# A change to a kernel

A Trainium2 kernel in Tile. Each change is traced through the code before it is run; then its result is given, and at the end why.

## The inputs

From the reference program:

~~~python
D_MODEL = 2048
BATCH = 1
SEQ = 512
DEPTH = 2
DEC_BATCH = 8
DEC_SEQ = 8
PAST_LEN = 4096
PAGE_SIZE = 128
D_MIX = D_MODEL
POOL_WIDTH = D_MIX // 2
POOL_WINDOWS = (2, 4, 8, 16)
POOL_GROUPS = len(POOL_WINDOWS)
POOL_GROUP_DIM = POOL_WIDTH // POOL_GROUPS
POOL_BUF = max(POOL_WINDOWS) - 1
RET_WIDTH = D_MIX - POOL_WIDTH
RET_HEADS = 4
RET_DK = RET_WIDTH // RET_HEADS
RET_DV = RET_WIDTH // RET_HEADS
RET_CHUNK = 128
ROPE_BASE = 10000.0
PLE_DIM = 256
EPS = 1e-6
SPLITS = (POOL_WIDTH, 2 * POOL_WIDTH, 2 * POOL_WIDTH + RET_HEADS * RET_DK,
          2 * POOL_WIDTH + 2 * RET_HEADS * RET_DK, 2 * POOL_WIDTH + 2 * RET_HEADS * RET_DK + RET_WIDTH)
IN_COLS = 2 * POOL_WIDTH + 2 * RET_HEADS * RET_DK + 2 * RET_WIDTH
kernel_name = "hybrid_pool_retention_decoder_step"
_drawn_inputs = setup_inputs
def setup_inputs(seed: int = 0) -> dict:
    key = jax.random.key(seed)
    ks = jax.random.split(key, 20)
    f32 = jnp.float32
    nrm = lambda k, shape, s: jax.random.normal(k, shape, f32) * s
    return {
        "x_prompt": nrm(ks[0], (BATCH, SEQ, D_MODEL), 1.0),
        "x_sample": nrm(ks[1], (DEC_BATCH, DEC_SEQ, D_MODEL), 1.0),
        "state_ret": nrm(ks[2], (DEPTH, DEC_BATCH, RET_HEADS, RET_DK, RET_DV), 0.5),
        "state_pool": nrm(ks[3], (DEPTH, DEC_BATCH, POOL_BUF, POOL_WIDTH), 1.0),
        "p_prompt": nrm(ks[4], (DEPTH, BATCH, SEQ, PLE_DIM), 1.0),
        "p_sample": nrm(ks[5], (DEPTH, DEC_BATCH, DEC_SEQ, PLE_DIM), 1.0),
        "w_in": nrm(ks[6], (DEPTH, D_MODEL, IN_COLS), D_MODEL ** -0.5),
        "w_pool": nrm(ks[7], (DEPTH, POOL_GROUPS, POOL_GROUP_DIM, POOL_GROUP_DIM), POOL_GROUP_DIM ** -0.5),
        "pool_scale": 1.0 + nrm(ks[8], (DEPTH, POOL_WIDTH), 0.02),
        "w_out": nrm(ks[9], (DEPTH, D_MIX, D_MODEL), D_MIX ** -0.5),
        "pre_g": 1.0 + nrm(ks[10], (DEPTH, D_MODEL), 0.02),
        "post_g": 1.0 + nrm(ks[11], (DEPTH, D_MODEL), 0.02),
        "w_ple": nrm(ks[12], (DEPTH, PLE_DIM, D_MODEL), PLE_DIM ** -0.5),
        "ple_g": 1.0 + nrm(ks[13], (DEPTH, D_MODEL), 0.02),
        "w_ple_gate": nrm(ks[14], (DEPTH, D_MODEL, D_MODEL), D_MODEL ** -0.5),
        "b_ple_gate": nrm(ks[15], (DEPTH, D_MODEL), 0.02),
    }
def setup_inputs(seed=0):
    import zlib
    import numpy as np
    out = dict(_drawn_inputs(seed))
    spreads = {}
    factors = {'pool_scale': 12.669, 'post_g': 7.836, 'ple_g': 15.225, 'b_ple_gate': 8.0}
    for name, (base, spread) in spreads.items():
        noise = np.random.default_rng([zlib.crc32(name.encode()), seed]).standard_normal(out[name].shape)
        drawn = base * np.exp(spread * noise) if base else spread * noise
        out[name] = __import__('jax').numpy.asarray(drawn.astype(out[name].dtype))
    for name, factor in factors.items():
        out[name] = (out[name] * factor).astype(out[name].dtype)
    return out
~~~

## The kernel

This version passes the check below. Parts that the changes do not touch are left out, as marked.

~~~python
from contextlib import ExitStack
import concourse.bass as bass
import concourse.tile as tile
from concourse import mybir
from concourse._compat import with_exitstack
F32 = mybir.dt.float32
F32R = mybir.dt.float32r
I32 = mybir.dt.int32
AF = mybir.ActivationFunctionType
ALU = mybir.AluOpType
PSUM = bass.MemoryType.PSUM
P = 128
L = 2
KT = 16
NP = 512
NB = 8
NS = 8
NT = NP + NB * NS
HN = NT // 2
NH = 4
DK = 256
WINDOWS = (2, 4, 8, 16)
BUF = 15
SEG = BUF + NS
EW = BUF + NP + NB * SEG
EPS = 1e-6
HB = 32
def half(ap, h):
    return ap[:, h * HN:(h + 1) * HN]
@with_exitstack
def decoder_kernel(ctx: ExitStack, tc: tile.TileContext, a, decay8):
    nc = tc.nc
    sb = ctx.enter_context(tc.tile_pool(name="sb", bufs=1))
    ps = ctx.enter_context(tc.tile_pool(name="ps", bufs=2, space=PSUM))
    BUFS = {"raw": 2, "wh": 4, "wl": 4, "S": 4, "long": 5, "tmp": 6, "d": 5, "part": 4, "x": 4, "u": 6, "g": 2, "smp": 2, "es": 2}
    def buf(tag, shape=(P, NT), dt=F32):
        return sb.tile(list(shape), dt, tag=tag, name=tag, bufs=BUFS.get(tag, 1))
    def slot(i, shape=(P, NT), dt=F32):
        return sb.tile(list(shape), dt, tag=f"m{i}", name=f"m{i}", bufs=1)
    class Ring:
        def __init__(self, first, n):
            self.first, self.n, self.i = first, n, 0
        def tile(self, shape=(P, NT), dt=F32):
            t = slot(self.first + self.i, shape, dt)
            self.i = (self.i + 1) % self.n
            return t
    def tmp():
        return buf("tmp")
    def load_const(name, shape):
        t = sb.tile(shape, F32, name="c_" + name)
        nc.sync.dma_start(out=t, in_=a[name])
        return t
    ones = sb.tile([P, P], F32, name="ones")
    nc.vector.memset(ones, 1.0)
    def dram(name, n=KT):
        return [tc.dram_tile([P, NT], F32, name=f"{name}{i}") for i in range(n)]
    x_dram, m_dram = dram("x"), [dram(f"m{l}") for l in range(L)]
    ple_dram = [dram(f"ple{l}") for l in range(L)]
    gate_dram = [dram(f"gate{l}") for l in range(L)]
    proj_dram = [dram(f"proj{l}", 48) for l in range(L)]
    def split(hi, lo, src, scale=None):
        if scale is None:
            nc.scalar.copy(hi, src)
            nc.vector.tensor_tensor(out=lo, in0=src, in1=hi.bitcast(F32), op=ALU.subtract)
        else:
            nc.scalar.activation(hi, src, AF.Copy, scale=scale)
            nc.vector.scalar_tensor_tensor(
                out=lo, in0=src, scalar=scale, in1=hi.bitcast(F32), op0=ALU.mult, op1=ALU.subtract
            )
    def load_weights(src):
        raw = buf("raw", (P, 16, P))
        nc.sync.dma_start(out=raw, in_=src)
        return raw
    def split_part(src):
        hi = buf("wh", (P, 4, P), F32R)
        lo = buf("wl", (P, 4, P), F32R)
        split(hi, lo, src)
        return hi, lo
    def split_weights(raw, first, n):
        parts = [split_part(raw[:, c:c + 4]) for c in range(first, first + n, 4)]
        return [(parts[k // 4][0][:, k % 4], parts[k // 4][1][:, k % 4]) for k in range(n)]
    def mm3(out, wh, wl, xh, xl, start, stop, **kw):
        nc.tensor.matmul(out, wh, xh, start=start, stop=False, **kw)
        nc.tensor.matmul(out, wh, xl, start=False, stop=False, **kw)
        nc.tensor.matmul(out, wl, xh, start=False, stop=stop, **kw)
    def acc_tile():
        return ps.tile([P, 512], F32, tag="acc", name="acc", bufs=4)
    def mix_tile():
        return ps.tile([P, 512], F32, tag="po", name="po", bufs=2)
    def bank(shape):
        return ps.tile(list(shape), F32, tag="pb", name="pb", bufs=2)
    def gemm(w, xs, new=acc_tile):
        acc = [new()[:, :HN] for _ in range(2)]
        n = len(w)
        for i, ((wh, wl), (xh, xl)) in enumerate(zip(w, xs)):
            for passno, (u, v) in enumerate(((wh, xh), (wh, xl), (wl, xh))):
                for h in range(2):
                    nc.tensor.matmul(
                        acc[h], u, v[:, h * HN:(h + 1) * HN],
                        start=(i == 0 and passno == 0), stop=(i == n - 1 and passno == 2),
                    )
        return acc
    def operand_set():
        return {n: [] for n in ("b11", "t1", "t2", "t3", "t4", "b21", "b22")}
    def operands(xs, pairs=range(4), ops=None):
        ops = operand_set() if ops is None else ops
        for j in pairs:
            x1, x2 = xs(2 * j), xs(2 * j + 1)
            b11, b12 = x1[:, :HN], x1[:, HN:]
            b21, b22 = x2[:, :HN], x2[:, HN:]
            o = slot(j, (P, 2, HN), F32R)
            split(o[:, 0], o[:, 1], b11)
            ops["b11"].append((o[:, 0], o[:, 1]))
            t12 = tmp()
            nc.vector.tensor_tensor(out=t12[:, :HN], in0=b12, in1=b11, op=ALU.subtract)
            nc.vector.tensor_tensor(out=t12[:, HN:], in0=b22, in1=t12[:, :HN], op=ALU.subtract)
            t34 = tmp()
            nc.vector.tensor_tensor(out=t34[:, :HN], in0=b22, in1=b12, op=ALU.subtract)
            nc.vector.tensor_tensor(out=t34[:, HN:], in0=b21, in1=t12[:, HN:], op=ALU.subtract)
            for base, src, n1, n2 in ((4, t12, "t1", "t2"), (12, t34, "t3", "t4"), (20, x2, "b21", "b22")):
                hi, lo = slot(base + 2 * j, (P, NT), F32R), slot(base + 2 * j + 1, (P, NT), F32R)
                split(hi, lo, src)
                ops[n1].append((hi[:, :HN], lo[:, :HN]))
                ops[n2].append((hi[:, HN:], lo[:, HN:]))
        return ops
    def unit(raw, ops, d0, d1, first):
        a11, a12, a21, a22 = (raw[:, 4 * i:4 * i + 4] for i in range(4))
        def combine(x, y, op, eng):
            s = buf("S", (P, 4, P))
            eng.tensor_tensor(out=s, in0=x, in1=y, op=op)
            return s
        def product(out, w, xs, start):
            wh, wl = split_part(w)
            for j, (xh, xl) in enumerate(xs):
                mm3(out, wh[:, j], wl[:, j], xh, xl, start and j == 0, j == 3, skip_group_check=True)
        def put(dst, src):
            if first:
                nc.scalar.copy(dst, src)
            else:
                nc.vector.tensor_tensor(out=dst, in0=dst, in1=src, op=ALU.add)
        def add(dst, src):
            nc.vector.tensor_tensor(out=dst, in0=dst, in1=src, op=ALU.add)
        p, q = acc_tile()[:, :HN], acc_tile()[:, :HN]
        c11, c12, c21, c22 = d0[:, :HN], d0[:, HN:], d1[:, :HN], d1[:, HN:]
        s1 = combine(a21, a22, ALU.add, nc.gpsimd)
        product(p, a11, ops["b11"], True)
        put(c11, p)
        yield
        product(q, s1, ops["t1"], True)
        s2 = combine(s1, a11, ALU.subtract, nc.vector)
        s4 = combine(a12, s2, ALU.subtract, nc.vector)
        product(p, s2, ops["t2"], False)
        put(c12, p)
        s3 = combine(a11, a21, ALU.subtract, nc.gpsimd)
        r = bank((P, HN))
        product(r, a12, ops["b21"], True)
        add(c11, r)
        product(p, s3, ops["t3"], False)
        put(c22, p)
        add(c22, q)
        yield
        product(p, a22, ops["t4"], False)
        put(c21, p)
        product(q, s4, ops["b22"], False)
        add(c12, q)
    def run_units(units):
        prev = None
        for u in units:
            next(u)
            if prev:
                next(prev, None)
            next(u)
            prev = u
        next(prev, None)
    def bcast_sum(src):
        t = [mix_tile()[:, :HN] for _ in range(2)]
        for h in range(2):
            nc.tensor.matmul(t[h], ones, half(src, h), start=True, stop=True)
        return t
    def rsqrt(out, sums, n):
        v, t = tmp(), tmp()
        for h in range(2):
            nc.vector.tensor_scalar(half(v, h), sums[h], 1.0 / n, EPS, op0=ALU.mult, op1=ALU.add)
        nc.vector.tensor_scalar(out.bitcast(I32), v.bitcast(I32), 1, None, op0=ALU.logical_shift_right)
        nc.vector.tensor_scalar(out.bitcast(I32), out.bitcast(I32), -1.0, float(0x5F3759DF), op0=ALU.mult, op1=ALU.add)
        for _ in range(3):
            nc.vector.scalar_tensor_tensor(out=t, in0=out, scalar=-0.5, in1=out, op0=ALU.mult, op1=ALU.mult)
            nc.vector.tensor_tensor(out=t, in0=t, in1=v, op=ALU.mult)
            nc.vector.scalar_tensor_tensor(out=out, in0=t, scalar=1.5, in1=out, op0=ALU.add, op1=ALU.mult)
    def square(out, src):
        if isinstance(src, list):
            for h in range(2):
                nc.scalar.activation(half(out, h), src[h], AF.Square)
        else:
            nc.scalar.activation(out, src, AF.Square)
    def square_into(acc, src, first):
        if first:
            square(acc, src)
        else:
            sq = tmp()
            square(sq, src)
            nc.gpsimd.tensor_tensor(out=acc, in0=acc, in1=sq, op=ALU.add)
    vec = {n: load_const(n, [P, L, KT]) for n in ("pre_g", "post_g", "ple_g", "b_gate")}
    vec["pool_scale"] = load_const("pool_scale", [P, L, 8])
    consts = {}
    def load_tables():
        consts["ident"] = load_const("ident", [P, P])
        consts["kdec"] = load_const("kdec", [P, NH, 4])
        consts["qdec_s"] = load_const("qdec_s", [P, NH, NS])
        consts["kdec_s"] = load_const("kdec_s", [P, NH, NS])
        consts["mask_s"] = load_const("mask_s", [64, NH, 64])
        consts["invcnt"] = load_const("invcnt", [P, 4, 16])
    def retention_state(l, h, s0_ring, qrep, kst, vst, po_s):
        for b in range(NB):
            bg, r = divmod(b, 4)
            rows = slice(32 * r, 32 * r + 32)
            s0 = s0_ring.tile((P, 2, DK))
# ... lines 218 to 221 left out
            for dt in range(2):
                nc.tensor.matmul(sp[:, dt], kst[rows, bg, dt * P:(dt + 1) * P], vst[rows, bg], start=True, stop=True)
            nc.vector.scalar_tensor_tensor(out=s0, in0=s0, scalar=decay8[h], in1=sp, op0=ALU.mult, op1=ALU.add)
            nc.sync.dma_start(out=a["new_ret_s"][l, b, h].rearrange("(t p) e -> p t e", p=P), in_=s0)
    pairs = []
    for h in range(NH):
        pairs += [8 + h, 12 + h, 16 + h, 20 + h]
    groups = (3, 2, 1, 0)
    for g in groups:
        pairs += [g, 4 + g]
    def in_first(l, raws):
        ss = buf("long") if l == 0 else stats["ss"]
        def xs(k):
            t = buf("x")
            nc.sync.dma_start(out=t, in_=a["x"][:, k] if l == 0 else x_dram[k])
            if l == 0:
                square_into(ss, t, k == 0)
            nc.scalar.activation(t, t, AF.Copy, scale=vec["pre_g"][:, l, k:k + 1])
            return t
        def rest():
            r2 = []
            for k in range(8, KT):
                t = buf("x")
                nc.sync.dma_start(out=t, in_=a["x"][:, k] if l == 0 else x_dram[k])
                if l == 0:
                    square_into(ss, t, False)
                i = 28 + 2 * (k - 8)
                hi, lo = slot(i, (P, NT), F32R), slot(i + 1, (P, NT), F32R)
                split(hi, lo, t, scale=vec["pre_g"][:, l, k:k + 1])
                r2.append((hi, lo))
            rB = buf("long")
            rsqrt(rB, bcast_sum(ss), KT * P)
            cos, sin = buf("long"), buf("long")
            nc.sync.dma_start(out=cos, in_=a["cos"])
            nc.sync.dma_start(out=sin, in_=a["sin"])
            nc.vector.tensor_tensor(out=cos, in0=cos, in1=rB, op=ALU.mult)
            nc.vector.tensor_tensor(out=sin, in0=sin, in1=rB, op=ALU.mult)
            return r2, rB, cos, sin
        ops = operands(xs)
        out = []
        keys = [("in1", p) for p in pairs] + [("in2", p) for p in pairs[:2]]
        def step(i, pr):
            fetch(l, raws, keys[i:i + 2])
            d = buf("d"), buf("d")
            yield from unit(raws.pop(("in1", pr)), ops, d[0], d[1], True)
            fetch(l, raws, keys[i + 2:i + 3])
            for c in range(2):
                nc.sync.dma_start(out=proj_dram[l][2 * pr + c], in_=d[c])
            if i == 3 and l == 0:
                load_tables()
            if i == 15:
                out.append(rest())
        run_units(step(i, pr) for i, pr in enumerate(pairs))
        return out[0]
    def fetch(l, raws, keys):
        for key in keys:
            if key not in raws:
                src = {"in1": "w_in1", "in2": "w_in2", "out": "w_out", "gate": "w_gate"}[key[0]]
                ap = a[src][l]
                for i in key[1:]:
                    ap = ap[i]
                raws[key] = load_weights(ap)
    def in_phase(l, raws, r2, rB, cos, sin):
        b_ring, st_ring, rot_ring, s0_ring = Ring(0, 12), Ring(12, 4), Ring(16, 8), Ring(24, 4)
        def columns(pr):
            keys = [("in2", p) for p in pairs] + [("out", 0, 0), ("out", 0, 1)]
            i = keys.index(("in2", pr))
            raw = raws.pop(("in2", pr))
            for c in range(2):
                t = buf("part")
                nc.sync.dma_start(out=t, in_=proj_dram[l][2 * pr + c])
                w = split_weights(raw, 8 * c, 8)
                if c == 1:
                    fetch(l, raws, keys[i + 1:i + 3])
                acc = gemm(w, r2)
                for h in range(2):
                    nc.vector.tensor_tensor(out=half(t, h), in0=acc[h], in1=half(t, h), op=ALU.add)
                yield t
        def rotary(pr):
            x = [rot_ring.tile() for _ in range(2)]
            u = [buf("d") for _ in range(2)]
            for i, t in enumerate(columns(pr)):
                nc.vector.tensor_tensor(out=x[i], in0=t, in1=cos, op=ALU.mult)
                nc.vector.tensor_tensor(out=u[i], in0=t, in1=sin, op=ALU.mult)
            nc.gpsimd.tensor_tensor(out=x[0], in0=x[0], in1=u[1], op=ALU.subtract)
            nc.gpsimd.tensor_tensor(out=x[1], in0=x[1], in1=u[0], op=ALU.add)
            return x
        def silu_gates(pr):
            for t in columns(pr):
                g, sg = buf("g"), buf("d")
                nc.vector.tensor_tensor(out=g, in0=t, in1=rB, op=ALU.mult)
                nc.scalar.activation(sg, g, AF.Sigmoid)
                nc.gpsimd.tensor_tensor(out=g, in0=g, in1=sg, op=ALU.mult)
                yield g
        def split_prompt(x):
            out = []
            for t in x:
                hi, lo = b_ring.tile((P, NP), F32R), b_ring.tile((P, NP), F32R)
                split(hi, lo, t[:, :NP])
                out.append((hi, lo))
            return out
        def by_batch(t):
            return t.rearrange("p d (b t) -> p (d b) t", t=NS)
        def sample_part(x, name, h):
            t = buf("smp", (P, 2, 64))
            for d in range(2):
                nc.vector.tensor_tensor(
                    out=t[:, d].rearrange("p (b t) -> p b t", t=NS), in0=x[d][:, NP:].rearrange("p (b t) -> p b t", t=NS),
                    in1=consts[name][:, h].unsqueeze(1).broadcast_to([P, NB, NS]), op=ALU.mult,
                )
            return t
# ... lines 333 to 349 left out
        def token_major(x, scale=None):
            out = []
            for j2 in range(2):
                tp = bank((P, 2, DK))
                for j in range(2):
                    for dt in range(2):
                        c = (2 * j2 + j) * P
                        nc.tensor.transpose(tp[:, j, dt * P:(dt + 1) * P], x[dt][:, c:c + P], consts["ident"])
                hi, lo = b_ring.tile((P, 2, DK), F32R), b_ring.tile((P, 2, DK), F32R)
                if scale is None:
                    split(hi, lo, tp)
                else:
                    for j in range(2):
                        jj = 2 * j2 + j
                        split(hi[:, j], lo[:, j], tp[:, j], scale=scale[:, jj:jj + 1])
                out += [(hi[:, j], lo[:, j]) for j in range(2)]
            return out
        def head(h):
# ... lines 368 to 381 left out
            v = [rot_ring.tile() for _ in range(2)]
# ... lines 383 to 395 left out
            for j in range(4):
# ... lines 397 to 405 left out
                sth, stl = st_ring.tile((P, NP), F32R), st_ring.tile((P, NP), F32R)
# ... lines 407 to 410 left out
            o = [rot_ring.tile() for _ in range(2)]
# ... lines 412 to 428 left out
            for e in range(2):
                for bg in range(2):
                    nc.tensor.transpose(pot[:, e, bg], osb[:, bg, e * P:(e + 1) * P], ident)
            for e in range(2):
                os = o[e][:, NP:].rearrange("p (b t) -> p b t", t=NS)
                new = pot[:, e].rearrange("p g (b r t) -> p (g b) r t", r=4, t=NS)[:, :, 0]
                nc.vector.tensor_tensor(out=os, in0=os, in1=new, op=ALU.add)
            sq, sq2 = tmp(), tmp()
            nc.scalar.activation(sq, o[0], AF.Square)
            nc.scalar.activation(sq2, o[1], AF.Square)
            nc.gpsimd.tensor_tensor(out=sq, in0=sq, in1=sq2, op=ALU.add)
            ro = tmp()
            rsqrt(ro, bcast_sum(sq), DK)
            for e in range(2):
                nc.vector.tensor_tensor(out=o[e], in0=o[e], in1=ro, op=ALU.mult)
            kt = token_major(k, scale=consts["kdec"][:, h])
            sf = bank((P, 2, DK))
            for dt in range(2):
                for j in range(4):
                    mm3(sf[:, dt], kt[j][0][:, dt * P:(dt + 1) * P], kt[j][1][:, dt * P:(dt + 1) * P],
                        vt[j][0], vt[j][1], j == 0, j == 3)
            so = s0_ring.tile((P, 2, DK))
# ... lines 451 to 455 left out
        def pool_group(g):
            w = WINDOWS[g]
            npool = buf("np", (P, 2, 9, BUF))
            wraw = buf("u", (P, 2, DK))
            nc.sync.dma_start(out=wraw, in_=a["w_pool"][l, g])
            es = buf("u", (P, 2, NB, SEG))
            nc.sync.dma_start(out=es, in_=a["state_pool"][l, :, 2 * g:2 * g + 2])
            wh, wl = buf("u", (P, 2, DK), F32R), buf("u", (P, 2, DK), F32R)
            split(wh, wl, wraw)
            xs = []
            for i, t in enumerate(columns(g)):
                e = buf("d", (P, BUF + NP))
                nc.vector.memset(e[:, :BUF], 0.0)
                nc.vector.tensor_tensor(out=e[:, BUF:], in0=t[:, :NP], in1=rB[:, :NP], op=ALU.mult)
                nc.vector.tensor_tensor(
                    out=es[:, i, :, BUF:], in0=t[:, NP:].rearrange("p (b s) -> p b s", s=NS),
                    in1=rB[:, NP:].rearrange("p (b s) -> p b s", s=NS), op=ALU.mult,
                )
                nc.scalar.copy(npool[:, i, 0], e[:, NP:NP + BUF])
                nc.scalar.copy(npool[:, i, 1:], es[:, i, :, NS:])
                s, ss, sh = e, es[:, i], 1
                while sh < w:
                    n = tmp()[:, :BUF + NP]
                    m = buf("es", (P, NB, SEG))
                    lo = 2 * sh - 1
                    nc.gpsimd.tensor_tensor(out=n[:, lo:], in0=s[:, lo:], in1=s[:, sh - 1:BUF + NP - sh], op=ALU.add)
                    nc.gpsimd.tensor_tensor(out=m[:, :, lo:], in0=ss[:, :, lo:], in1=ss[:, :, sh - 1:SEG - sh], op=ALU.add)
                    s, ss, sh = n, m, 2 * sh
                p = tmp()
                nc.vector.tensor_tensor(out=p[:, :16], in0=s[:, BUF:BUF + 16], in1=consts["invcnt"][:, g], op=ALU.mult)
                nc.vector.tensor_tensor(out=p[:, :16], in0=p[:, :16], in1=e[:, BUF:BUF + 16], op=ALU.subtract)
                nc.vector.scalar_tensor_tensor(
                    out=p[:, 16:NP], in0=s[:, BUF + 16:], scalar=1.0 / w, in1=e[:, BUF + 16:], op0=ALU.mult, op1=ALU.subtract
                )
                nc.vector.scalar_tensor_tensor(
                    out=p[:, NP:].rearrange("p (b s) -> p b s", s=NS), in0=ss[:, :, BUF:], scalar=1.0 / w,
                    in1=es[:, i, :, BUF:], op0=ALU.mult, op1=ALU.subtract,
                )
                hi, lo = buf("u", (P, NT), F32R), buf("u", (P, NT), F32R)
                split(hi, lo, p)
                xs.append((hi, lo))
            nc.sync.dma_start(out=a["new_pool"][l, :, 2 * g:2 * g + 2], in_=npool)
            for c, gate in enumerate(silu_gates(4 + g)):
                acc = gemm([(wh[:, i, c * P:(c + 1) * P], wl[:, i, c * P:(c + 1) * P]) for i in range(2)], xs, mix_tile)
                kt = 2 * g + c
                y = buf("d")
                for i in range(2):
                    nc.vector.scalar_tensor_tensor(
                        out=half(y, i), in0=acc[i], scalar=vec["pool_scale"][:, l, kt:kt + 1], in1=half(gate, i),
                        op0=ALU.mult, op1=ALU.mult,
                    )
                nc.sync.dma_start(out=m_dram[l][kt], in_=y)
        for h in range(NH):
            head(h)
        out_ops = operand_set()
        for j, g in enumerate(groups):
            pool_group(g)
            operands(mix_loader(l, 8), [j], out_ops)
        return out_ops
    def mix_loader(l, first):
        def xs(k):
            t = buf("x")
            nc.sync.dma_start(out=t, in_=m_dram[l][first + k])
            return t
        return xs
    def out_phase(l, raws, ops_out):
        mo = [None] * KT
        ssm = buf("long")
        keys = [("out", g, p) for g in range(2) for p in range(8)]
        ops = {0: ops_out}
        def out_step(n, g, p):
            cts = (2 * p, 2 * p + 1)
            if g not in ops:
                ops[g] = operands(mix_loader(l, 0))
            fetch(l, raws, keys[n:n + 2])
            if g == 0:
                for ct in cts:
                    mo[ct] = slot(28 + ct)
            yield from unit(raws.pop(keys[n]), ops[g], mo[cts[0]], mo[cts[1]], g == 0)
            fetch(l, raws, keys[n + 2:n + 3])
            if g:
                for ct in cts:
                    square_into(ssm, mo[ct], ct == 0)
        run_units(out_step(n, *key[1:]) for n, key in enumerate(keys))
        rM = buf("long")
        rsqrt(rM, bcast_sum(ssm), KT * P)
        pp = []
        for k in range(2):
            t = buf("x")
            nc.sync.dma_start(out=t, in_=a["p"][l, :, k])
            hi, lo = buf("d", (P, NT), F32R), buf("d", (P, NT), F32R)
            split(hi, lo, t)
            pp.append((hi, lo))
        ssp = buf("long")
        for c8 in range(2):
            raw = load_weights(a["w_ple"][l, :, c8 * 8:(c8 + 1) * 8].rearrange("p c k n -> p (c k) n"))
            w = split_weights(raw, 0, 16)
            for c in range(8):
                ct = c8 * 8 + c
                acc = gemm(w[2 * c:2 * c + 2], pp)
                t = tmp()
                for i in range(2):
                    nc.scalar.activation(half(t, i), acc[i], AF.Copy, scale=vec["ple_g"][:, l, ct:ct + 1])
                square_into(ssp, acc, ct == 0)
                nc.sync.dma_start(out=ple_dram[l][ct], in_=t)
        def residual(first):
            def xs(k):
                kt = first + k
                m = mo[kt]
                xr = buf("x")
                nc.sync.dma_start(out=xr, in_=a["x"][:, kt] if l == 0 else x_dram[kt])
                nc.vector.scalar_tensor_tensor(
                    out=m, in0=m, scalar=vec["post_g"][:, l, kt:kt + 1], in1=rM, op0=ALU.mult, op1=ALU.mult
                )
                nc.gpsimd.tensor_tensor(out=m, in0=m, in1=xr, op=ALU.add)
                return m
            return xs
        if l < L - 1:
            stats["ss"] = buf("long")
        rP = buf("long")
        keys = [("gate", g, p) for g in range(2) for p in range(8)]
        after = [("in1", p) for p in pairs[:2]] if l < L - 1 else []
        gate_ops = {}
        def gate_step(n, g, p):
            cts = (2 * p, 2 * p + 1)
            if g not in gate_ops:
                gate_ops[g] = operands(residual(8 * g))
            fetch(l, raws, keys[n:n + 2])
            d = [buf("part" if g else "d") for ct in cts]
            if g:
                for ct, t in zip(cts, d):
                    nc.sync.dma_start(out=t, in_=gate_dram[l][ct])
            yield from unit(raws.pop(keys[n]), gate_ops[g], d[0], d[1], g == 0)
            if n + 2 < len(keys):
                fetch(l, raws, keys[n + 2:n + 3])
            else:
                fetch(l + 1, raws, after[n + 2 - len(keys):n + 3 - len(keys)])
            for ct, t in zip(cts, d):
                if g:
                    gated(ct, t)
                else:
                    nc.sync.dma_start(out=gate_dram[l][ct], in_=t)
            if n == 1:
                rsqrt(rP, bcast_sum(ssp), KT * P)
        def gated(ct, t):
            nc.scalar.activation(t, t, AF.Sigmoid, bias=vec["b_gate"][:, l, ct:ct + 1])
            pl = buf("x")
            nc.sync.dma_start(out=pl, in_=ple_dram[l][ct])
            nc.vector.tensor_tensor(out=pl, in0=pl, in1=rP, op=ALU.mult)
            nc.vector.tensor_tensor(out=pl, in0=pl, in1=t, op=ALU.mult)
            nc.gpsimd.tensor_tensor(out=mo[ct], in0=mo[ct], in1=pl, op=ALU.add)
            if l == L - 1:
                nc.sync.dma_start(out=a["y"][:, ct], in_=mo[ct])
            else:
                nc.sync.dma_start(out=x_dram[ct], in_=mo[ct])
                square_into(stats["ss"], mo[ct], ct == 0)
        run_units(gate_step(n, *key[1:]) for n, key in enumerate(keys))
    stats = {}
    raws = {("in1", p): load_weights(a["w_in1"][0, p]) for p in pairs[:1]}
    for l in range(L):
        state = in_first(l, raws)
        ops = in_phase(l, raws, *state)
        out_phase(l, raws, ops)
def _tables(np):
    f = np.float32
    half = DK // 2
    inv = (10000.0 ** (-(np.arange(half, dtype=f) / f(half))).astype(np.float64)).astype(f)
    pos = np.concatenate([np.arange(NP), 4096 + np.tile(np.arange(NS), NB)]).astype(f)
    ang = (inv[:, None] * pos[None, :]).astype(np.float64)
    lg = np.log(f(1.0) - f(2.0) ** (f(-5.0) - np.arange(NH, dtype=f))).astype(np.float64)
    sc = DK ** -0.5
    p = np.arange(P)
    d = (np.arange(640) - P)[None, :] - p[:, None]
    mask = np.where(d[:, None] >= 0, np.exp(np.maximum(d, 0)[:, None] * lg[None, :, None]) * sc, 0.0)
    tok = np.arange(64)
    t, b = tok % NS, tok // NS
    ds = t[None, :] - t[:, None]
    ok = (b[None, :] == b[:, None]) & (ds >= 0)
    mask_s = np.where(ok[:, None], np.exp(np.maximum(ds, 0)[:, None] * lg[None, :, None]) * sc, 0.0)
    kdec = np.exp((NP - 1 - (p[:, None, None] + P * np.arange(4)[None, None, :])) * lg[None, :, None]) * sc
    ones = np.ones((P, 1, 1))
    qdec_s = ones * np.exp((t[:NS] + 1)[None, :] * lg[:, None])[None]
    kdec_s = ones * (np.exp((NS - 1 - t[:NS])[None, :] * lg[:, None]) * sc)[None]
    w = np.array(WINDOWS)
    invcnt = ones * (1.0 / np.minimum(np.arange(16)[None, :] + 1, w[:, None]))[None]
    tables = {
        "cos": np.cos(ang), "sin": np.sin(ang), "ident": np.eye(P),
        "kdec": kdec, "qdec_s": qdec_s, "kdec_s": kdec_s,
        "mask_s": mask_s, "mask_p": mask, "invcnt": invcnt,
    }
    return {k: np.ascontiguousarray(v.astype(f)) for k, v in tables.items()}, [float(np.exp(NS * g)) for g in lg]
def kernel(x_prompt, x_sample, state_ret, state_pool, p_prompt, p_sample, w_in, w_pool, pool_scale, w_out,
# ... lines 648 to 651 left out
    def cols(w):
        l, k, c = w.shape
        return np.asarray(w).reshape(l, k // P, P, c // P, P).transpose(0, 3, 2, 1, 4)
    def strassen(w):
        l, k, c = w.shape
        w = np.asarray(w).reshape(l, k // (8 * P), 4, 2, P, c // (2 * P), 2, P)
        return w.transpose(0, 1, 5, 4, 6, 3, 2, 7).reshape(l, k // (8 * P), c // (2 * P), P, 16, P)
    def per_channel(v):
        return np.asarray(v).reshape(L, -1, P).transpose(2, 0, 1)
    arrays, decay8 = _tables(np)
    x = np.concatenate([np.asarray(x_prompt).reshape(NP, -1), np.asarray(x_sample).reshape(NB * NS, -1)])
    p = np.concatenate([np.asarray(p_prompt).reshape(L, NP, -1), np.asarray(p_sample).reshape(L, NB * NS, -1)], axis=1)
    sp = np.asarray(state_pool).reshape(L, NB, BUF, 8, P).transpose(0, 4, 3, 1, 2)
    sp = np.concatenate([sp, np.zeros(sp.shape[:-1] + (NS,), sp.dtype)], axis=-1)
    arrays.update(
        x=x.T.reshape(KT, P, NT).transpose(1, 0, 2),
        p=p.transpose(0, 2, 1).reshape(L, 2, P, NT).transpose(0, 2, 1, 3),
        state_ret=np.asarray(state_ret),
        state_pool=sp.reshape(L, P, 8, NB * SEG),
        w_in1=strassen(w_in)[:, 0],
        w_in2=np.asarray(w_in).reshape(L, 2, 8, P, 24, 2, P)[:, 1].transpose(0, 3, 2, 4, 1, 5).reshape(L, 24, P, 16, P),
        w_out=strassen(w_out)[:, ::-1], w_gate=strassen(w_ple_gate),
        w_ple=cols(w_ple).transpose(0, 2, 1, 3, 4),
        w_pool=np.asarray(w_pool).reshape(L, 4, 2, P, DK).transpose(0, 1, 3, 2, 4),
        pre_g=per_channel(pre_g), post_g=per_channel(post_g), ple_g=per_channel(ple_g),
        b_gate=per_channel(b_ple_gate), pool_scale=per_channel(pool_scale),
    )
# ... lines 679 to 683 left out
    aps = {k: nc.dram_tensor("in_" + k, v.shape, mybir.dt.from_np(v.dtype), kind="ExternalInput").ap() for k, v in arrays.items()}
    aps.update({k: nc.dram_tensor("out_" + k, s, F32, kind="ExternalOutput").ap() for k, s in outs.items()})
# ... lines 686 to 699 left out
~~~

## The check

Each version is built for the chip and then run in the instruction-level simulator with its race detector on. The run must end, and the outputs must be finite and agree with the reference within bounds. A version can fail by a data race, a semaphore race, a deadlock, NaN or inf, wrong values, a read of memory that it has not written, or a refusal by the build. The simulator fills memory that was never written with NaN and refuses most reads of bytes that still belong to an earlier tile. Tile gives a tile its slot at its first write; tiles of one tag take their slots in the order in which the code first writes them, while other ready work may be reordered; a deadlock over slots is found when the kernel is built. The race detector takes semaphore waits and drains, with what follows from them, as order. Queue order serves between TensorE's matmuls and transposes, except in the row-tile case below; on another engine it does not order a compute instruction's write after an earlier compute instruction's read, whatever the distance. It also counts as data races, when nothing orders them, two engines on one PSUM bank and 32-partition quadrant, reads included; two matmuls from different row tiles of one tiling mode into one bank and quadrant; and two Pool instructions in which different Q7 cores both read or both write the same 16 partitions, the cores being counted from each operand's start partition. A wait on an engine's compute instruction covers its earlier compute instructions. Most reads of SBUF or PSUM bytes last written under another tensor's name are refused, padding included.

## Change 1, to the kernel above

~~~diff
--- before.py
+++ after.py
@@ -1,4 +1,4 @@
-from contextlib import ExitStack
+from contextlib import ExitStack, nullcontext
 import concourse.bass as bass
 import concourse.tile as tile
 from concourse import mybir
@@ -17,6 +17,7 @@
 NS = 8
 NT = NP + NB * NS
 HN = NT // 2
+QN = NT // 4
 NH = 4
 DK = 256
 WINDOWS = (2, 4, 8, 16)
@@ -32,7 +33,7 @@
     nc = tc.nc
     sb = ctx.enter_context(tc.tile_pool(name="sb", bufs=1))
     ps = ctx.enter_context(tc.tile_pool(name="ps", bufs=2, space=PSUM))
-    BUFS = {"raw": 2, "wh": 4, "wl": 4, "S": 4, "long": 5, "tmp": 6, "d": 5, "part": 4, "x": 4, "u": 6, "g": 2, "smp": 2, "es": 2}
+    BUFS = {"raw": 2, "wh": 4, "wl": 4, "S": 3, "long": 5, "tmp": 5, "d": 5, "part": 4, "x": 4, "u": 6, "g": 2, "smp": 2, "es": 2}
     def buf(tag, shape=(P, NT), dt=F32):
         return sb.tile(list(shape), dt, tag=tag, name=tag, bufs=BUFS.get(tag, 1))
     def slot(i, shape=(P, NT), dt=F32):
@@ -50,8 +51,12 @@
         t = sb.tile(shape, F32, name="c_" + name)
         nc.sync.dma_start(out=t, in_=a[name])
         return t
-    ones = sb.tile([P, P], F32, name="ones")
+    ones = sb.tile([P, 32], F32, name="ones")
     nc.vector.memset(ones, 1.0)
+    pick = sb.tile([P, P], F32, name="pick")
+    nc.vector.memset(pick, 0.0)
+    for q in range(4):
+        nc.vector.memset(pick[32 * q:32 * q + 1], 1.0)
     def dram(name, n=KT):
         return [tc.dram_tile([P, NT], F32, name=f"{name}{i}") for i in range(n)]
     x_dram, m_dram = dram("x"), [dram(f"m{l}") for l in range(L)]
@@ -61,10 +66,10 @@
     def split(hi, lo, src, scale=None):
         if scale is None:
             nc.scalar.copy(hi, src)
-            nc.vector.tensor_tensor(out=lo, in0=src, in1=hi.bitcast(F32), op=ALU.subtract)
+            return nc.vector.tensor_tensor(out=lo, in0=src, in1=hi.bitcast(F32), op=ALU.subtract)
         else:
             nc.scalar.activation(hi, src, AF.Copy, scale=scale)
-            nc.vector.scalar_tensor_tensor(
+            return nc.vector.scalar_tensor_tensor(
                 out=lo, in0=src, scalar=scale, in1=hi.bitcast(F32), op0=ALU.mult, op1=ALU.subtract
             )
     def load_weights(src):
@@ -102,24 +107,32 @@
         return acc
     def operand_set():
         return {n: [] for n in ("b11", "t1", "t2", "t3", "t4", "b21", "b22")}
-    def operands(xs, pairs=range(4), ops=None):
+    def order(ops):
+        return tc.issue_after(ops["tail"].ins) if "tail" in ops else nullcontext()
+    def own_slots(j):
+        return [(lambda dims, i=i: slot(i, dims, F32R)) for i in (j, 4 + 2 * j, 5 + 2 * j, 12 + 2 * j, 13 + 2 * j, 20 + 2 * j, 21 + 2 * j)]
+    def spare_slots():
+        return [(lambda dims, tag=tag: buf(tag, dims, F32R)) for tag in ["part"] + 6 * ["u"]]
+    def operands(xs, pairs=range(4), ops=None, tag="d", slots=own_slots):
         ops = operand_set() if ops is None else ops
         for j in pairs:
-            x1, x2 = xs(2 * j), xs(2 * j + 1)
+            new = iter(slots(j))
+            with order(ops):
+                x1, x2 = xs(2 * j), xs(2 * j + 1)
             b11, b12 = x1[:, :HN], x1[:, HN:]
             b21, b22 = x2[:, :HN], x2[:, HN:]
-            o = slot(j, (P, 2, HN), F32R)
+            o = next(new)((P, 2, HN))
             split(o[:, 0], o[:, 1], b11)
             ops["b11"].append((o[:, 0], o[:, 1]))
-            t12 = tmp()
+            t12 = buf(tag)
             nc.vector.tensor_tensor(out=t12[:, :HN], in0=b12, in1=b11, op=ALU.subtract)
             nc.vector.tensor_tensor(out=t12[:, HN:], in0=b22, in1=t12[:, :HN], op=ALU.subtract)
-            t34 = tmp()
+            t34 = buf(tag)
             nc.vector.tensor_tensor(out=t34[:, :HN], in0=b22, in1=b12, op=ALU.subtract)
-            nc.vector.tensor_tensor(out=t34[:, HN:], in0=b21, in1=t12[:, HN:], op=ALU.subtract)
-            for base, src, n1, n2 in ((4, t12, "t1", "t2"), (12, t34, "t3", "t4"), (20, x2, "b21", "b22")):
-                hi, lo = slot(base + 2 * j, (P, NT), F32R), slot(base + 2 * j + 1, (P, NT), F32R)
-                split(hi, lo, src)
+            ops["tail"] = nc.vector.tensor_tensor(out=t34[:, HN:], in0=b21, in1=t12[:, HN:], op=ALU.subtract)
+            for src, n1, n2 in ((t12, "t1", "t2"), (t34, "t3", "t4"), (x2, "b21", "b22")):
+                hi, lo = next(new)((P, NT)), next(new)((P, NT))
+                ops["last"] = split(hi, lo, src)
                 ops[n1].append((hi[:, :HN], lo[:, :HN]))
                 ops[n2].append((hi[:, HN:], lo[:, HN:]))
         return ops
@@ -139,7 +152,7 @@
             else:
                 nc.vector.tensor_tensor(out=dst, in0=dst, in1=src, op=ALU.add)
         def add(dst, src):
-            nc.vector.tensor_tensor(out=dst, in0=dst, in1=src, op=ALU.add)
+            return nc.vector.tensor_tensor(out=dst, in0=dst, in1=src, op=ALU.add)
         p, q = acc_tile()[:, :HN], acc_tile()[:, :HN]
         c11, c12, c21, c22 = d0[:, :HN], d0[:, HN:], d1[:, :HN], d1[:, HN:]
         s1 = combine(a21, a22, ALU.add, nc.gpsimd)
@@ -162,7 +175,7 @@
         product(p, a22, ops["t4"], False)
         put(c21, p)
         product(q, s4, ops["b22"], False)
-        add(c12, q)
+        ops["tail"] = add(c12, q)
     def run_units(units):
         prev = None
         for u in units:
@@ -172,21 +185,28 @@
             next(u)
             prev = u
         next(prev, None)
-    def bcast_sum(src):
-        t = [mix_tile()[:, :HN] for _ in range(2)]
+    def token_sums(sums, src, start, stop):
+        for q in range(4):
+            nc.tensor.matmul(sums[32 * q:32 * q + 32], ones, src[:, q * QN:(q + 1) * QN], start=start, stop=stop)
+    def rsqrt(out, srcs, n, sums=None):
+        if sums is None:
+            sums = mix_tile()[:, :QN]
+            for i, src in enumerate(srcs):
+                token_sums(sums, src, i == 0, i == len(srcs) - 1)
+        v, t, r = (w[:, i * QN:(i + 1) * QN] for w in (tmp(),) for i in range(3))
+        nc.vector.tensor_scalar(v, sums, 1.0 / n, EPS, op0=ALU.mult, op1=ALU.add)
+        nc.vector.tensor_scalar(r.bitcast(I32), v.bitcast(I32), 1, None, op0=ALU.logical_shift_right)
+        nc.vector.tensor_scalar(r.bitcast(I32), r.bitcast(I32), -1.0, float(0x5F3759DF), op0=ALU.mult, op1=ALU.add)
+        for _ in range(3):
+            nc.vector.scalar_tensor_tensor(out=t, in0=r, scalar=-0.5, in1=r, op0=ALU.mult, op1=ALU.mult)
+            nc.vector.tensor_tensor(out=t, in0=t, in1=v, op=ALU.mult)
+            nc.vector.scalar_tensor_tensor(out=r, in0=t, scalar=1.5, in1=r, op0=ALU.add, op1=ALU.mult)
         for h in range(2):
-            nc.tensor.matmul(t[h], ones, half(src, h), start=True, stop=True)
-        return t
-    def rsqrt(out, sums, n):
-        v, t = tmp(), tmp()
-        for h in range(2):
-            nc.vector.tensor_scalar(half(v, h), sums[h], 1.0 / n, EPS, op0=ALU.mult, op1=ALU.add)
-        nc.vector.tensor_scalar(out.bitcast(I32), v.bitcast(I32), 1, None, op0=ALU.logical_shift_right)
-        nc.vector.tensor_scalar(out.bitcast(I32), out.bitcast(I32), -1.0, float(0x5F3759DF), op0=ALU.mult, op1=ALU.add)
-        for _ in range(3):
-            nc.vector.scalar_tensor_tensor(out=t, in0=out, scalar=-0.5, in1=out, op0=ALU.mult, op1=ALU.mult)
-            nc.vector.tensor_tensor(out=t, in0=t, in1=v, op=ALU.mult)
-            nc.vector.scalar_tensor_tensor(out=out, in0=t, scalar=1.5, in1=out, op0=ALU.add, op1=ALU.mult)
+            rows = mix_tile()[:, :HN]
+            for q in (2 * h, 2 * h + 1):
+                part = slice(32 * q, 32 * q + 32)
+                nc.tensor.matmul(rows[:, (q % 2) * QN:(q % 2 + 1) * QN], pick[part], r[part], start=True, stop=True)
+            nc.scalar.copy(half(out, h), rows)
     def square(out, src):
         if isinstance(src, list):
             for h in range(2):
@@ -229,13 +249,12 @@
     groups = (3, 2, 1, 0)
     for g in groups:
         pairs += [g, 4 + g]
-    def in_first(l, raws):
+    def in_first(l, raws, ops):
         ss = buf("long") if l == 0 else stats["ss"]
         def xs(k):
             t = buf("x")
-            nc.sync.dma_start(out=t, in_=a["x"][:, k] if l == 0 else x_dram[k])
-            if l == 0:
-                square_into(ss, t, k == 0)
+            nc.sync.dma_start(out=t, in_=a["x"][:, k])
+            square_into(ss, t, k == 0)
             nc.scalar.activation(t, t, AF.Copy, scale=vec["pre_g"][:, l, k:k + 1])
             return t
         def rest():
@@ -250,14 +269,15 @@
                 split(hi, lo, t, scale=vec["pre_g"][:, l, k:k + 1])
                 r2.append((hi, lo))
             rB = buf("long")
-            rsqrt(rB, bcast_sum(ss), KT * P)
+            rsqrt(rB, [ss], KT * P)
             cos, sin = buf("long"), buf("long")
             nc.sync.dma_start(out=cos, in_=a["cos"])
             nc.sync.dma_start(out=sin, in_=a["sin"])
             nc.vector.tensor_tensor(out=cos, in0=cos, in1=rB, op=ALU.mult)
             nc.vector.tensor_tensor(out=sin, in0=sin, in1=rB, op=ALU.mult)
             return r2, rB, cos, sin
-        ops = operands(xs)
+        if ops is None:
+            ops = operands(xs)
         out = []
         keys = [("in1", p) for p in pairs] + [("in2", p) for p in pairs[:2]]
         def step(i, pr):
@@ -276,7 +296,7 @@
     def fetch(l, raws, keys):
         for key in keys:
             if key not in raws:
-                src = {"in1": "w_in1", "in2": "w_in2", "out": "w_out", "gate": "w_gate"}[key[0]]
+                src = {"in1": "w_in1", "in2": "w_in2", "out": "w_out", "gate1": "w_gate1", "gate2": "w_gate2"}[key[0]]
                 ap = a[src][l]
                 for i in key[1:]:
                     ap = ap[i]
@@ -308,10 +328,9 @@
             return x
         def silu_gates(pr):
             for t in columns(pr):
-                g, sg = buf("g"), buf("d")
+                g = buf("g")
                 nc.vector.tensor_tensor(out=g, in0=t, in1=rB, op=ALU.mult)
-                nc.scalar.activation(sg, g, AF.Sigmoid)
-                nc.gpsimd.tensor_tensor(out=g, in0=g, in1=sg, op=ALU.mult)
+                nc.scalar.activation(g, g, AF.Silu)
                 yield g
         def split_prompt(x):
             out = []
@@ -436,9 +455,8 @@
             sq, sq2 = tmp(), tmp()
             nc.scalar.activation(sq, o[0], AF.Square)
             nc.scalar.activation(sq2, o[1], AF.Square)
-            nc.gpsimd.tensor_tensor(out=sq, in0=sq, in1=sq2, op=ALU.add)
             ro = tmp()
-            rsqrt(ro, bcast_sum(sq), DK)
+            rsqrt(ro, [sq, sq2], DK)
             for e in range(2):
                 nc.vector.tensor_tensor(out=o[e], in0=o[e], in1=ro, op=ALU.mult)
             kt = token_major(k, scale=consts["kdec"][:, h])
@@ -510,7 +528,7 @@
         out_ops = operand_set()
         for j, g in enumerate(groups):
             pool_group(g)
-            operands(mix_loader(l, 8), [j], out_ops)
+            operands(mix_loader(l, 8), [j], out_ops, tag="part")
         return out_ops
     def mix_loader(l, first):
         def xs(k):
@@ -522,23 +540,29 @@
         mo = [None] * KT
         ssm = buf("long")
         keys = [("out", g, p) for g in range(2) for p in range(8)]
-        ops = {0: ops_out}
+        ops = {0: ops_out, 1: operand_set()}
         def out_step(n, g, p):
             cts = (2 * p, 2 * p + 1)
-            if g not in ops:
-                ops[g] = operands(mix_loader(l, 0))
             fetch(l, raws, keys[n:n + 2])
             if g == 0:
                 for ct in cts:
                     mo[ct] = slot(28 + ct)
             yield from unit(raws.pop(keys[n]), ops[g], mo[cts[0]], mo[cts[1]], g == 0)
             fetch(l, raws, keys[n + 2:n + 3])
+            if g == 0 and 3 <= p < 7:
+                j = p - 4
+                with order(ops[0]):
+                    operands(mix_loader(l, 0), [j + 1], ops[1], slots=(lambda _: spare_slots()) if j < 0 else lambda _: own_slots(j))
             if g:
                 for ct in cts:
-                    square_into(ssm, mo[ct], ct == 0)
+                    if ct < KT - 2:
+                        square_into(ssm, mo[ct], ct == 0)
         run_units(out_step(n, *key[1:]) for n, key in enumerate(keys))
         rM = buf("long")
-        rsqrt(rM, bcast_sum(ssm), KT * P)
+        last = [tmp() for _ in range(2)]
+        for i, t in enumerate(last):
+            square(t, mo[KT - 2 + i])
+        rsqrt(rM, [ssm] + last, KT * P)
         pp = []
         for k in range(2):
             t = buf("x")
@@ -546,17 +570,18 @@
             hi, lo = buf("d", (P, NT), F32R), buf("d", (P, NT), F32R)
             split(hi, lo, t)
             pp.append((hi, lo))
-        ssp = buf("long")
+        sums = mix_tile()[:, :QN]
         for c8 in range(2):
             raw = load_weights(a["w_ple"][l, :, c8 * 8:(c8 + 1) * 8].rearrange("p c k n -> p (c k) n"))
             w = split_weights(raw, 0, 16)
             for c in range(8):
                 ct = c8 * 8 + c
                 acc = gemm(w[2 * c:2 * c + 2], pp)
-                t = tmp()
+                t, sq = buf("part"), tmp()
+                square(sq, acc)
                 for i in range(2):
-                    nc.scalar.activation(half(t, i), acc[i], AF.Copy, scale=vec["ple_g"][:, l, ct:ct + 1])
-                square_into(ssp, acc, ct == 0)
+                    nc.scalar.copy(half(t, i), acc[i])
+                token_sums(sums, sq, ct == 0, ct == KT - 1)
                 nc.sync.dma_start(out=ple_dram[l][ct], in_=t)
         def residual(first):
             def xs(k):
@@ -567,41 +592,19 @@
                 nc.vector.scalar_tensor_tensor(
                     out=m, in0=m, scalar=vec["post_g"][:, l, kt:kt + 1], in1=rM, op0=ALU.mult, op1=ALU.mult
                 )
-                nc.gpsimd.tensor_tensor(out=m, in0=m, in1=xr, op=ALU.add)
+                nc.vector.tensor_tensor(out=m, in0=m, in1=xr, op=ALU.add)
                 return m
             return xs
         if l < L - 1:
             stats["ss"] = buf("long")
         rP = buf("long")
-        keys = [("gate", g, p) for g in range(2) for p in range(8)]
-        after = [("in1", p) for p in pairs[:2]] if l < L - 1 else []
-        gate_ops = {}
-        def gate_step(n, g, p):
-            cts = (2 * p, 2 * p + 1)
-            if g not in gate_ops:
-                gate_ops[g] = operands(residual(8 * g))
-            fetch(l, raws, keys[n:n + 2])
-            d = [buf("part" if g else "d") for ct in cts]
-            if g:
-                for ct, t in zip(cts, d):
-                    nc.sync.dma_start(out=t, in_=gate_dram[l][ct])
-            yield from unit(raws.pop(keys[n]), gate_ops[g], d[0], d[1], g == 0)
-            if n + 2 < len(keys):
-                fetch(l, raws, keys[n + 2:n + 3])
-            else:
-                fetch(l + 1, raws, after[n + 2 - len(keys):n + 3 - len(keys)])
-            for ct, t in zip(cts, d):
-                if g:
-                    gated(ct, t)
-                else:
-                    nc.sync.dma_start(out=gate_dram[l][ct], in_=t)
-            if n == 1:
-                rsqrt(rP, bcast_sum(ssp), KT * P)
         def gated(ct, t):
             nc.scalar.activation(t, t, AF.Sigmoid, bias=vec["b_gate"][:, l, ct:ct + 1])
             pl = buf("x")
             nc.sync.dma_start(out=pl, in_=ple_dram[l][ct])
-            nc.vector.tensor_tensor(out=pl, in0=pl, in1=rP, op=ALU.mult)
+            nc.vector.scalar_tensor_tensor(
+                out=pl, in0=pl, scalar=vec["ple_g"][:, l, ct:ct + 1], in1=rP, op0=ALU.mult, op1=ALU.mult
+            )
             nc.vector.tensor_tensor(out=pl, in0=pl, in1=t, op=ALU.mult)
             nc.gpsimd.tensor_tensor(out=mo[ct], in0=mo[ct], in1=pl, op=ALU.add)
             if l == L - 1:
@@ -609,13 +612,59 @@
             else:
                 nc.sync.dma_start(out=x_dram[ct], in_=mo[ct])
                 square_into(stats["ss"], mo[ct], ct == 0)
-        run_units(gate_step(n, *key[1:]) for n, key in enumerate(keys))
+        keys = [("gate1", p) for p in range(8)] + [("gate2", p) for p in range(8)]
+        if l < L - 1:
+            keys += [("in1", p) for p in pairs[:2]]
+        def fetch_gate(n, m):
+            for i in range(n, min(m, len(keys))):
+                fetch(l if i < 16 else l + 1, raws, keys[i:i + 1])
+        gate_ops = operands(residual(0), tag="u")
+        def gate_step(p):
+            fetch_gate(p, p + 2)
+            d = [buf("d") for _ in range(2)]
+            yield from unit(raws.pop(("gate1", p)), gate_ops, d[0], d[1], True)
+            fetch_gate(p + 2, p + 3)
+            for c in range(2):
+                nc.sync.dma_start(out=gate_dram[l][2 * p + c], in_=d[c])
+            if p == 0:
+                rsqrt(rP, None, KT * P, sums)
+            if p < 4:
+                hi, lo = (buf("u" if p < 3 else "g", (P, NT), F32R) for _ in range(2))
+            else:
+                hi, lo = (slot(m, (P, NT), F32R) for m in ((3, 10), (11, 18), (19, 26), (27, 2))[p - 4])
+            with order(gate_ops):
+                split(hi, lo, x2(p))
+            g2.append((hi, lo))
+        x2, g2 = residual(8), []
+        run_units(gate_step(p) for p in range(8))
+        def next_xs(k):
+            t = buf("x")
+            nc.scalar.activation(t, mo[k], AF.Copy, scale=vec["pre_g"][:, l + 1, k:k + 1])
+            return t
+        next_ops = operand_set() if l < L - 1 else None
+        for p in range(8):
+            raw = raws.pop(("gate2", p))
+            for c in range(2):
+                ct = 2 * p + c
+                t = buf("part")
+                nc.sync.dma_start(out=t, in_=gate_dram[l][ct])
+                w = split_weights(raw, 8 * c, 8)
+                if c == 1:
+                    fetch_gate(p + 9, p + 11)
+                acc = gemm(w, g2)
+                for h in range(2):
+                    nc.vector.tensor_tensor(out=half(t, h), in0=acc[h], in1=half(t, h), op=ALU.add)
+                gated(ct, t)
+            if l < L - 1 and p >= 4:
+                operands(next_xs, [p - 4], next_ops)
+        return next_ops
     stats = {}
     raws = {("in1", p): load_weights(a["w_in1"][0, p]) for p in pairs[:1]}
+    ops = None
     for l in range(L):
-        state = in_first(l, raws)
+        state = in_first(l, raws, ops)
         ops = in_phase(l, raws, *state)
-        out_phase(l, raws, ops)
+        ops = out_phase(l, raws, ops)
 def _tables(np):
     f = np.float32
     half = DK // 2
@@ -656,6 +705,10 @@
         l, k, c = w.shape
         w = np.asarray(w).reshape(l, k // (8 * P), 4, 2, P, c // (2 * P), 2, P)
         return w.transpose(0, 1, 5, 4, 6, 3, 2, 7).reshape(l, k // (8 * P), c // (2 * P), P, 16, P)
+    def second_half(w):
+        l, k, c = w.shape
+        w = np.asarray(w).reshape(l, 2, 8, P, c // (2 * P), 2, P)[:, 1]
+        return w.transpose(0, 3, 2, 4, 1, 5).reshape(l, c // (2 * P), P, 16, P)
     def per_channel(v):
         return np.asarray(v).reshape(L, -1, P).transpose(2, 0, 1)
     arrays, decay8 = _tables(np)
@@ -669,8 +722,8 @@
         state_ret=np.asarray(state_ret),
         state_pool=sp.reshape(L, P, 8, NB * SEG),
         w_in1=strassen(w_in)[:, 0],
-        w_in2=np.asarray(w_in).reshape(L, 2, 8, P, 24, 2, P)[:, 1].transpose(0, 3, 2, 4, 1, 5).reshape(L, 24, P, 16, P),
-        w_out=strassen(w_out)[:, ::-1], w_gate=strassen(w_ple_gate),
+        w_in2=second_half(w_in),
+        w_out=strassen(w_out)[:, ::-1], w_gate1=strassen(w_ple_gate)[:, 0], w_gate2=second_half(w_ple_gate),
         w_ple=cols(w_ple).transpose(0, 2, 1, 3, 4),
         w_pool=np.asarray(w_pool).reshape(L, 4, 2, P, DK).transpose(0, 1, 3, 2, 4),
         pre_g=per_channel(pre_g), post_g=per_channel(post_g), ple_g=per_channel(ple_g),
~~~

### Trace

1. The diff, hunk by hunk.
- Imports `nullcontext`; adds `QN = 144`.
- `BUFS`: "S" 4→3, "tmp" 6→5.
- `ones` becomes [128,32]; new `pick` [128,128], zero except rows 0, 32, 64, 96.
- `split` and `add` return their instruction; `unit` stores `ops["tail"]`.
- `operands`: `order` (issue_after), `own_slots`, `spare_slots` ("part" + 6 "u"); t12/t34 move to a chosen tag.
- `bcast_sum` replaced by `token_sums` and a new `rsqrt`, both on PSUM tag "po" (2 bufs).
- `in_first` takes `ops`; `fetch` gains gate1/gate2.
- `silu_gates` uses `AF.Silu` in place.
- `head`: `rsqrt(ro, [sq, sq2], DK)`.
- `in_phase`: operands with tag "part".
- `out_phase`: g=1 operands built during g=0; `last` squares; PLE sums in a long-lived "po" tile; `ple_g` moves into `gated`; gate split into Strassen half and plain half; `next_ops`.
- Host: `second_half`, `w_gate1`, `w_gate2`.

2. `token_sums`. `matmul(sums[32q:32q+32], ones, src[:, q*144:(q+1)*144])`: K=128, M=32, N=144. The output sits in quadrant q of one bank. These are four column tiles with the same rows. The Trainium skill, "PSUM — Partial Sum Buffer", states that a first matmul clears bits only over the bank's quadrants it writes, and that different column tiles may share a bank. So q=1's `start=True` leaves q=0's bits alone, and the second source (`sq2`, start False) adds. In the PLE loop ct=0 starts, ct=1..15 add, and the interleaved `gemm` writes "acc" tiles. All 128 partitions × 144 columns are written before `tensor_scalar(v, sums, ...)` reads them.

3. Newton part. `v, t, r` are columns 0:144, 144:288, 288:432 of one `tmp` tile. `r` is first written by the shift from `v`, and `t` is written before it is read. All operands start at partition 0.

4. The broadcast in `rsqrt`. For h=0, `rows = mix_tile()[:, :HN]` is one [128,512] fp32 tile, one bank.
- q=0: `pick[0:32]`, `r[0:32]` → `rows[:, 0:144]`, all 128 partitions.
- q=1: `pick[32:64]`, `r[32:64]` → `rows[:, 144:288]`, all 128 partitions.
- For h=1, q=2 uses rows 64:96 and q=3 uses rows 96:128, into one new `rows` tile.

The values are right in principle: row 32q of `pick` is one, so each output partition gets `r[32q, :]`, and `start=True` on q=1 clears bits but not q=0's data.

Are the two matmuls ordered? The Trainium skill, "TensorE: Matmul & The Clock Gate", states that the row tile follows the start partition of `lhsT`/`rhs`, and that K=32 matmuls at partitions 32i run concurrently. So q=0 is row tile 0 and q=1 is row tile 32, both in the 32×128 mode. Both write all four quadrants of the same bank. The PSUM page states that different row tiles may not access one bank at once, that software must synchronise them, and that the collision was measured even with few columns.

Between the two lines there is no instruction. For their inputs both depend only on the last VectorE write of `r` and on the `pick` memsets; their output columns are disjoint, so no data dependence joins them. Tile gives two TensorE instructions queue order only. The check says queue order does not serve across row tiles and counts exactly this pair as a data race. The pair exists in every `rsqrt` call, the first being `rsqrt(rB, [ss], KT * P)` in `rest()` at layer 0, i=15.

`retention_state` also uses `rows = slice(32 * r, ...)`; the line that makes `sp` is left out. It lies inside the per-`b` loop, and both printed matmuls of one trip use the same rows, so the printed lines show no such pair there.

5. "po" slots, since a build deadlock would come first. In a plain `rsqrt`: `sums` takes slot A, `rows` h=0 slot B, `rows` h=1 needs A, released after `tensor_scalar(v, sums...)`. For `rP`: `sums` is held from the PLE loop to `gate_step(0)`. Units use "acc" and "pb" only. `rM`'s `rows` tiles are written earlier and freed by `nc.scalar.copy`. `rows` h=0 takes the other slot, and h=1 takes `sums`' slot after the read. Any "po" use in `head` is in left-out lines.

6. "S" at 3. Unit n writes s1, s2, s4, s3. s3 is the fourth and needs s1's slot; s1's readers are the split for q and `s2 = combine(s1, a11)`, both earlier. The next unit's s1 takes s2's slot; s2 is read by s4 and its own split, both before. The next s2 takes s3's slot, s3 being read by its own split before; the next s4 takes s4's slot, and `run_units` emits `product(q, s4, ...)` of the previous unit before it. The cycle does not close.

7. "tmp" at 5. In `head`: sq, sq2, ro, w is 4 printed tiles. For `rM`: `last` ×2 plus w is 3. In `pool_group` with w=16: four `n`, then `p` is the fifth, reading only the last `n`.

8. Moved tags. `in_phase` "part": t12, t34 die after their splits. "d" in `in_first`: 2 per pair before the units. `out_step` p=3 takes `spare_slots`: one "part" and six "u", whose earlier holders (pool_group(0)'s `xs`, `wh`, `wl`) are finished. These live until g=1 ends; PLE's "part" tiles come later.

9. `out_step` p=4,5,6 call `own_slots(0)`, `(1)`, `(2)`: m0, m4, m5, m12, m13, m20, m21 and so on. `ops[0]` holds these and units p=5,6,7 still read them, so the new writes must wait for unit 7's matmuls. The pending t12/t34 fill "d": 2 from p=3 (freed), then 6 more against 5 slots, and "x" holds x2 of each pending pair: p=4 keeps x2, p=5 keeps x2, p=6 needs two of the 4 slots, x1 slots being freed except by the pending b11 split. That chain can stall, but g=0 units use neither "d" nor "x", so unit 7 completes provided Tile may reorder ready work past the stalled splits, as the check states. `order` adds only edges to earlier tails. A deadlock here is possible, not shown.

10. `gate_step` p=4..6 writes m3, m10, m11, m18, m19, m26, held by `gate_ops` pair 3 until unit 7 ends; the same reordering argument applies. "u": t12/t34 ×4 cycle through 6 slots, then g2 takes six. `next_ops` uses pair j=p-4 slots: j=0 at p=4 is free of g2; j=2 needs m2 and j=3 needs m3, m10…, held by g2 until gate2 p=7's `gemm`. j=2 is emitted after p=6 and waits for p=7. It holds two "x" and two "d"; p=7's `gated` needs "x" tiles later in tag order, with two slots left. It resolves.

11. Values. `sq` squares the unscaled `acc`, as before; `ple_g` is applied once in `gated`. `ssm` covers ct 0..13, `last` adds 14 and 15. `ops[1]` receives pairs 0,1,2,3 in order. `second_half` matches the old `w_in2` expression with 24 = 6144/256. `next_xs` reads `mo[0..7]` after `gated` of ct≤7. SBUF: minus 2304 and 2048, minus 384, plus 512 bytes; a net shrink.

12. Weighing. The row-tile pair of step 4 is certain on every schedule and is met at the first `rsqrt` of layer 0. A build deadlock from steps 9–10 would precede it but was not found to close. A builder refusal of the tile at partition 96 or of the `pick` memsets is not indicated. The forecast is a data race on the `rows` bank.

Verdict before the run: it fails with a data race (chance of passing: 14 in 100).

### Result

The version failed with a data race.

~~~text
PsumBankConflict: PSUM bank conflict (core 0): PE WRITE(po_2726) and the earlier PE WRITE(po_2726) both use PSUM bank 7, partitions 0-31, and nothing orders them: the earlier instruction is PE instruction #1426 and engine PE is only synchronized with PE instructions through #1408. PSUM collision: two Tensor Engine matmuls from different row tiles (stationary operands at SBUF partitions 0 and 32, tiling mode 32x128) write the same PSUM bank quadrant (partitions 0-127 and 0-127) without ordering. The PE array runs different row tiles of one tiling mode concurrently; on trn2 this is NRT error 1004 (PSUM_COLLISION) at 4 or more fp32 columns per matmul and silently wrong sums at 1-2 columns.
Prior Instruction I-2727 :  PE Matmult wait:S[DVE_49]>=264 out=[dt.float32@po_2726_set:[[512, 128], [1, 144]]] in=[dt.float32@tmp_2713_set+288:[[576, 32], [1, 144]], dt.float32@pick_63_set:[[128, 32], [1, 128]]] start_tensor_calc=True stop_tensor_calc=True tile_size=(32, 128) tile_position=(0, 0) 
Current Instruction I-2728 :  PE Matmult out=[dt.float32@po_2726_set+144:[[512, 128], [1, 144]]] in=[dt.float32@tmp_2713_set+18720:[[576, 32], [1, 144]], dt.float32@pick_63_set+4096:[[128, 32], [1, 128]]] start_tensor_calc=True stop_tensor_calc=True tile_size=(32, 128) tile_position=(32, 0)  update:S[PE_49]+=7
~~~

## Trying a fix

Step 4 found this fault. The earlier instruction I-2727 is `rsqrt`'s q=0 matmul, from partition 0, and I-2728 is q=1's, from partition 32. Both write `po_2726`, bank 7, in mode 32x128, at columns 0 and 144. Each row tile needs its own PSUM tile and copy, q=2 and q=3 included.

~~~diff
--- before.py
+++ after.py
@@ -202,10 +202,9 @@
             nc.vector.tensor_tensor(out=t, in0=t, in1=v, op=ALU.mult)
             nc.vector.scalar_tensor_tensor(out=r, in0=t, scalar=1.5, in1=r, op0=ALU.add, op1=ALU.mult)
-        for h in range(2):
-            rows = mix_tile()[:, :HN]
-            for q in (2 * h, 2 * h + 1):
-                part = slice(32 * q, 32 * q + 32)
-                nc.tensor.matmul(rows[:, (q % 2) * QN:(q % 2 + 1) * QN], pick[part], r[part], start=True, stop=True)
-            nc.scalar.copy(half(out, h), rows)
+        for q in range(4):
+            rows = mix_tile()[:, :QN]
+            part = slice(32 * q, 32 * q + 32)
+            nc.tensor.matmul(rows, pick[part], r[part], start=True, stop=True)
+            nc.scalar.copy(out[:, q * QN:(q + 1) * QN], rows)
     def square(out, src):
         if isinstance(src, list):
~~~

Two live `rows` tiles now lie in different banks. A later q reuses a bank only after the ScalarE copy of its previous holder, or after VectorE's read of `sums`, so it is ordered behind the earlier matmul. The tag keeps two slots and every holder is released by a read, so no slot cycle appears. The four copies cover all 576 columns. The remaining risk is a fault later in the changed gate phase that the early stop hid. Chance of passing: 82 in 100.

The patched version passed the check.

The pass confirms that separate tiles close the collision and that no second fault was hidden; the patched version was not run on a chip. It cures the fault and gives up the shared bank: q=2 and q=3 now wait for a copy to free a slot. "needs its own PSUM tile and copy" is too strong, since a wait between the matmuls would serve. "every holder is released by a read" guesses at left-out lines of `head`.

## Why change 1 failed

The rule comes from the message and agrees with the Trainium skill, "PSUM — Partial Sum Buffer": TensorE writes from different row tiles of one tiling mode into one bank and quadrant collide, with an error at 4 or more fp32 columns. The slices here are wider, so a chip would be harmed too. Before the change, `bcast_sum` used all 128 rows of `ones` and gave each half its own `mix_tile()`, so no two row tiles met.

The trace in hindsight. The forecast was right. Step 4 decided it and named the pair that the message reports. Step 10 is right that the wait resolves: for j=2, `o` goes into m2, which `g2` keeps until the `gemm` of p=7, and j=3 is emitted after p=7 and waits on nothing later. Its count for j=2 is too high: only the `b11` split needs m2, while the splits of t12, t34 and x2 go to m8, m9, m16, m17, m24 and m25, which `g2` does not hold. So only x1 has to stay, one "x" tile and no "d" tile. Step 5 is false where it puts every "po" use of `head` in left-out lines: the printed `rsqrt(ro, [sq, sq2], DK)` takes three "po" tiles, as in the plain case. Step 9 understates the "x" count: the b11 splits of p=4 and p=5 wait for m0 and m1, so each keeps x1 as well as x2, and all 4 slots are held when p=6 asks for two. The build of the failing version found no slot deadlock and refused neither the tile at partition 96 nor the `pick` memsets, and the pass of the patched version bears out steps 5 to 11 in their outcome. That the failing call is the one in `rest()` is likely; the message does not name it. The remarks on `sp` (step 4), other "po" use in `head` (step 5) and the "tmp" count (step 7) rested on left-out lines.

To carry over. When a change slices the operands of matmuls at partitions 32q, list each matmul's row tile and output bank: two different row tiles of one tiling mode that write one bank and quadrant with nothing to order them can collide even at disjoint columns, so give each its own PSUM tile or put a wait between them.
